# A change to a kernel

A Trainium2 kernel in Tile. Each change is traced through the code before it is run; then its result is given, and at the end why.

## The inputs

From the reference program:

~~~python
D_MODEL = 1024
BATCH = 1
SEQ = 512
DEPTH = 2
DEC_BATCH = 8
DEC_SEQ = 16
PAST_LEN = 512
CHUNK = 64
LEFT_CHUNKS = 8
BAND_LEFT = LEFT_CHUNKS * CHUNK
BAND = BAND_LEFT + CHUNK
N_HEADS = 16
HEAD_DIM = D_MODEL // N_HEADS
CONV_WIDTH = 31
CONV_HIST = CONV_WIDTH - 1
FFN_HIDDEN = -(-8 * D_MODEL // (3 * 256)) * 256
REL_CLIP = 128
N_REL = 2 * REL_CLIP + 1
N_A_LAYERS = DEPTH // 2
N_B_LAYERS = DEPTH - N_A_LAYERS
EPS = 1e-6
NEG_INF = -1e30
kernel_name = "yoco_conformer_chunk_band_attention_stream_step"
_drawn_inputs = setup_inputs
def setup_inputs(seed: int = 0) -> dict:
    key = jax.random.key(seed)
    ks = jax.random.split(key, 32)
    D, F, HD = D_MODEL, FFN_HIDDEN, N_HEADS * HEAD_DIM
    cache_rows = min(BAND_LEFT, PAST_LEN)
    def nrm(k, shape, scale):
        return jax.random.normal(k, shape, jnp.float32) * scale
    return {
        "x_prompt": nrm(ks[0], (BATCH, SEQ, D), 1.0),
        "x_sample": nrm(ks[1], (DEC_BATCH, DEC_SEQ, D), 1.0),
        "cache_conv": nrm(ks[2], (N_A_LAYERS, DEC_BATCH, CONV_HIST, D), 0.5),
        "cache_k": nrm(ks[3], (DEC_BATCH, cache_rows, N_HEADS, HEAD_DIM), 1.0),
        "cache_v": nrm(ks[4], (DEC_BATCH, cache_rows, N_HEADS, HEAD_DIM), 1.0),
        "norm_conv": 1.0 + nrm(ks[5], (N_A_LAYERS, D), 0.01),
        "w_pw1": nrm(ks[6], (N_A_LAYERS, D, 2 * D), D ** -0.5),
        "b_pw1": nrm(ks[7], (N_A_LAYERS, 2 * D), 0.01),
        "w_dw": nrm(ks[8], (N_A_LAYERS, CONV_WIDTH, D), CONV_WIDTH ** -0.5),
        "b_dw": nrm(ks[9], (N_A_LAYERS, D), 0.01),
        "ln_g": 1.0 + nrm(ks[10], (N_A_LAYERS, D), 0.01),
        "ln_b": nrm(ks[11], (N_A_LAYERS, D), 0.01),
        "w_pw2": nrm(ks[12], (N_A_LAYERS, D, D), D ** -0.5),
        "b_pw2": nrm(ks[13], (N_A_LAYERS, D), 0.01),
        "norm_kv": 1.0 + nrm(ks[14], (D,), 0.01),
        "w_kv": nrm(ks[15], (D, 2 * HD), D ** -0.5),
        "norm_attn": 1.0 + nrm(ks[16], (N_B_LAYERS, D), 0.01),
        "w_q": nrm(ks[17], (N_B_LAYERS, D, HD), D ** -0.5),
        "w_o": nrm(ks[18], (N_B_LAYERS, HD, D), HD ** -0.5),
        "rel_bias": nrm(ks[19], (N_B_LAYERS, N_HEADS, N_REL), 0.2),
        "norm_ffn": 1.0 + nrm(ks[20], (DEPTH, D), 0.01),
        "w_ffn_in": nrm(ks[21], (DEPTH, D, 2 * F), D ** -0.5),
        "w_ffn_out": nrm(ks[22], (DEPTH, F, D), F ** -0.5),
        "norm_final": 1.0 + nrm(ks[23], (D,), 0.01),
    }
def setup_inputs(seed=0):
    import zlib
    import numpy as np
    out = dict(_drawn_inputs(seed))
    spreads = {}
    factors = {'norm_conv': 5.064,
     'b_pw1': 5.259,
     'b_dw': 3.99,
     'ln_g': 7.641,
     'ln_b': 7.876,
     'b_pw2': 4.632,
     'norm_kv': 23.48,
     'norm_attn': 33.34,
     'rel_bias': 10.666,
     'norm_ffn': 6.19,
     'norm_final': 33.823,
     'cache_k': 4.098,
     'cache_v': 8.0}
    for name, (base, spread) in spreads.items():
        noise = np.random.default_rng([zlib.crc32(name.encode()), seed]).standard_normal(out[name].shape)
        drawn = base * np.exp(spread * noise) if base else spread * noise
        out[name] = __import__('jax').numpy.asarray(drawn.astype(out[name].dtype))
    for name, factor in factors.items():
        out[name] = (out[name] * factor).astype(out[name].dtype)
    return out
~~~

## The kernel

This version passes the check below. Parts that the changes do not touch are left out, as marked.

~~~python
from contextlib import ExitStack, contextmanager, nullcontext
import concourse.bass as bass
import concourse.tile as tile
from concourse import mybir
from concourse._compat import with_exitstack
from concourse.masks import make_identity
F32 = mybir.dt.float32
F32R = mybir.dt.float32r
I32 = mybir.dt.int32
AF = mybir.ActivationFunctionType
ALU = mybir.AluOpType
PSUM = bass.MemoryType.PSUM
P = 128
D = 1024
KT = D // P
# ... lines 16 to 20 left out
T = 512
NB = 8
SB = 16
W = 31
HIST = W - 1
SEG = HIST + SB
NSC = NB * SEG
NPC = HIST + T + 2
RELW = 384
NT = T + NB * SB
EPS = 1e-6
# ... lines 32 to 38 left out
HP = 2000
CUT, LCUT = 8, (7, 5)
GAPS, GAPS1 = (1, 12, 2), (5, 3, 12, 4)
POOLED = 14, 21, 26, W
PO = {2: 0, 4: 1}
PL1 = (0, 2, 0, 0, 0, 0, 0, 0)
PL2 = (0, 0)
M2 = ((0, 1, 2, 3), (2, 3, 0, 1))
SQ = 'aaaaaaaa'
NB1 = 2
CVT = 4
HA = T + NB * SB - 320 - NB * SB
NXA, NXB = NB * SEG + HIST + HA, HIST + 320
SSQ = 'avavavaa'
SCUT = 8
CB, QB, KB = 8, 1, 1
NSTD = 3
NH = NT // 2
X11, X21, XT2, XT1, XT3, XT4, X22 = range(7)
NCH, CW = 3, 6
HIX = {X11: 0, X21: 1, XT1: 2, XT2: 3, XT3: 4, X22: 5, XT4: 6}
QORD = """50' a0 a1 10' 50" 10" 20 60' 30' 51' 60" 30" 51" 70 11 21 40 61 31 52 71 12 22 41 62 32 53 72
          13 23 42 63 33"""
# ... lines 62 to 68 stand in the diff
HELD, HELD2 = {(2, 0): 8}, {(2, 0): 18}
V_NCONV, V_BPW1, V_BDW, V_LNG, V_LNB, V_BPW2 = 0, 8, 24, 32, 40, 48
V_NKV, V_NATT, V_NFFN, V_NFIN, V_N = 56, 64, 72, 88, 96
V_DW, V_DW4, V_NDW = 0, KT * W, KT * W + KT * 32
@with_exitstack
def tile_trunk(ctx, tc, xT, vecs, hist, w_pw1, w_pw2, w_in0, w_out0, w_os0, w_in1, w_out1, w_os1,
               w_kq, w_v, w_o, rel, kc, vc, y_out, convp_out, convs_out, k_out, v_out):
    nc = tc.nc
    cst = ctx.enter_context(tc.tile_pool(name="cst", bufs=1))
    wp = ctx.enter_context(tc.tile_pool(name="wp", bufs=2))
    early = tps = ExitStack()
    xp = early.enter_context(tc.tile_pool(name="xp", bufs=1))
    w2 = early.enter_context(tc.tile_pool(name="w2", bufs=2, space=PSUM))
    uid = [0]
    split_end = [None]
    gr = list(GS)
    tw = [320]
    sqt = ["sq", "acc", 1]
    mm = tps.enter_context(tc.tile_pool(name="mm0", bufs=4, space=PSUM))
    tp = tps.enter_context(tc.tile_pool(name="tp0", bufs=2))
    def nm(s):
        uid[0] += 1
        return f"{s}_{uid[0]}"
    def mmt(n=512):
        return mm.tile([P, n], F32, tag="mm", name=nm("mm"))
    def w2t():
        return w2.tile([P, 1024], F32, tag="w2", name=nm("w2"))
    h = cst.tile([P, KT, NT], F32, name="h", tag="h")
    norm_end = {"xh": [], "n": [], "t": None}
    def load_x(g):
        g0, n = gr[g]
        for k in range(0, KT, 2):
            norm_end["x"] = nc.sync.dma_start(h[:, k:k + 2, g0:g0 + n], xT[g][:, k:k + 2, :]).ins
# ... lines 102 to 106 left out
    mhalf = cst.tile([P, 4], F32, name="mhalf", tag="mhalf")
    nc.gpsimd.memset(mhalf, -0.5)
    onec = cst.tile([P, 1], F32, name="onec", tag="onec")
    nc.gpsimd.memset(onec, 1.0 / D)
    hb1 = cst.tile([P, 2 * KT], F32, name="hb1", tag="hb1")
    nc.vector.tensor_scalar(out=hb1, in0=vec[:, V_BPW1:V_BPW1 + 2 * KT], scalar1=0.5,
                            scalar2=None, op0=ALU.mult)
    def col(base, i):
        return vec[:, base + i:base + i + 1]
    @contextmanager
    def behind(*ins):
        with ExitStack() as st:
            for i in ins:
                st.enter_context(tc.issue_after(i))
            yield
    def warm(n):
        pt = mmt()
        for _ in range(n):
            end = nc.tensor.matmul(pt[:, 0:P], ident, ident, start=True, stop=True)
        return end.ins
    def wsplit(src, k, n, parts=1, pool=0, cuts=1, gains=None, late=False, ties=()):
        raw = wp.tile([P, 2048], F32, tag="raw", name=nm("raw"))
        hi = wp.tile([P, 2048], F32R, tag="whi", name=nm("whi"))
        lo = wp.tile([P, 2048], F32R, tag="wlo", name=nm("wlo"))
        sz = k * n
        if parts > 1:
            nc.sync.dma_start(raw[:, :sz].rearrange("p (m c) -> p m c", m=parts), src)
        else:
            src = src if len(src.shape) == 2 else src.rearrange("p m c -> p (m c)")
            for i in range(cuts):
                a, b = sz * i // cuts, sz * (i + 1) // cuts
                with behind(norm_end["x"]) if cuts > 2 else nullcontext():
                    nc.sync.dma_start(raw[:, a:b], src[:, a:b])
        if gains is not None:
            for a, b, gain in gains:
                nc.scalar.activation(out=hi[:, a:b], in_=raw[:, a:b], func=AF.Copy, scale=gain)
                nc.vector.scalar_tensor_tensor(out=lo[:, a:b], in0=raw[:, a:b], scalar=gain,
                                               in1=hi[:, a:b].bitcast(F32), op0=ALU.mult,
                                               op1=ALU.subtract)
            return hi, lo
        def split():
            with tc.high_priority(offset=HP):
                for i in range(cuts):
# ... lines 150 to 156 stand in the diff
                            with behind(*tie):
                                eng.tensor_tensor(out=lo[:, a:b], in0=raw[:, a:b],
                                                  in1=hi[:, a:b].bitcast(F32), op=ALU.subtract)
            return hi, lo
        return split if late else split()
    def xsplit(src, hi, lo):
        split_end[0] = nc.scalar.activation(out=hi, in_=src, func=AF.Copy).ins
        norm_end["xh"].append(split_end[0])
        nc.vector.tensor_tensor(out=lo, in0=src, in1=hi.bitcast(F32), op=ALU.subtract)
    def new_xs(g):
        n = gr[g][1]
        return (xp.tile([P, KT, n], F32R, tag=f"xh{g}", name=nm("xh")),
                xp.tile([P, KT, n], F32R, tag=f"xl{g}", name=nm("xl")))
    def mm3(ps, wts, xs, first=True, stop=True):
        last = len(wts) - 1
        for i, ((wh, wl), (xh, xl)) in enumerate(zip(wts, xs)):
            nc.tensor.matmul(ps, wh, xh, start=(first and i == 0), stop=False)
            nc.tensor.matmul(ps, wl, xh, start=False, stop=False)
            end = nc.tensor.matmul(ps, wh, xl, start=False, stop=(stop and i == last))
        return end
    def square(s, n, eng="a", q=None):
        if q is None:
            q = tp.tile([P, tw[0]], F32, tag=sqt[0], name=nm("sq"))
        if eng == "a":
            norm_end["sq"] = nc.scalar.activation(out=q[:, :n], in_=s, func=AF.Square).ins
        else:
            e = nc.vector if eng == "v" else nc.gpsimd
            e.tensor_tensor(out=q[:, :n], in0=s, in1=s, op=ALU.mult)
        return q[:, :n]
    def tiles(n):
        return [min(t, n - P) for t in range(0, n, P)]
    mean_end = [None]
    def colmean(st, pieces, n, cut, tag, eng=nc.gpsimd, accp=None):
        nt = len(tiles(n))
        srcs = []
        prev = acc = None
        for s in pieces[:cut]:
            if prev is None:
                prev = s()
                continue
            if acc is None:
                acc = accp or tp.tile([P, tw[0]], F32, tag=sqt[1], name=nm("acc"), bufs=sqt[2])
            norm_end["acc"] = eng.tensor_tensor(out=acc[:, :n], in0=prev, in1=s(), op=ALU.add).ins
            prev = acc[:, :n]
        if prev is not None:
            srcs.append(lambda: prev)
        srcs += pieces[cut:]
        w = len(srcs)
        for k, f in enumerate(srcs):
            s = f()
            for t, a in enumerate(tiles(n)):
                mean_end[0] = nc.tensor.matmul(st[:, 512 + t * w + k:513 + t * w + k], s[:, a:a + P],
                                               onec, start=True, stop=True).ins
        r = tp.tile([P, 4], F32, tag=tag, name=nm(tag))
        if w > 1:
            nc.vector.tensor_reduce(out=r[:, :nt],
                                    in_=st[:, 512:512 + nt * w].rearrange("p (t k) -> p t k", k=w),
                                    op=ALU.add, axis=mybir.AxisListType.X)
            return r, r[:, :nt]
        return r, st[:, 512:512 + nt]
    norm_spread = [None]
    def spread(st, r, n, ins=False):
        for t, a in enumerate(tiles(n)):
            end = nc.tensor.matmul(st[:, a:a + P], r[:, t:t + 1].to_broadcast([P, P]), ident,
                                   start=True, stop=True)
        norm_spread[0] = end.ins
        return end.ins if ins else st[:, :n]
    def rsqrt(y, v):
        u = tp.tile([P, 4], F32, tag="rsu", name=nm("rsu"))[:, :y.shape[-1]]
        nc.vector.tensor_scalar(out=y.bitcast(I32), in0=v.bitcast(I32), scalar1=-0.5,
                                scalar2=1597463007.0, op0=ALU.mult, op1=ALU.add)
        nc.vector.tensor_scalar(out=v, in0=v, scalar1=-0.5, scalar2=None, op0=ALU.mult)
        for _ in range(3):
            nc.vector.tensor_tensor(out=u, in0=y, in1=y, op=ALU.mult)
            nc.vector.tensor_tensor(out=u, in0=u, in1=v, op=ALU.mult)
            nc.vector.scalar_tensor_tensor(out=y, in0=u, scalar=1.5, in1=y, op0=ALU.add,
                                           op1=ALU.mult)
    def rstd_bc(pieces, n, engs=SQ, cut=CUT, r2=None, eng=nc.gpsimd, newton=False,
                accp=None, sqs=None, hook=None):
        st = w2t()
        nt = len(tiles(n))
        r, v = colmean(st, [lambda s=s, e=e, i=i: square(s, n, e, sqs and sqs[i])
                         for i, (s, e) in enumerate(zip(pieces, engs))], n,
                       cut, "rst", eng, accp)
        norm_end["rst"] = nc.vector.tensor_scalar(out=r[:, :nt], in0=v, scalar1=EPS, scalar2=None,
                                                  op0=ALU.add).ins
        if r2 is None:
            r2 = tp.tile([P, 4], F32, tag="rst2", name=nm("rst2"))
        if newton:
            rsqrt(r2[:, :nt], r[:, :nt])
        else:
            norm_end["pow"] = nc.gpsimd.tensor_tensor(out=r2[:, :nt], in0=r[:, :nt],
                                                      in1=mhalf[:, :nt], op=ALU.pow).ins
        if hook:
            hook()
        return spread(st, r2, n), r2
# ... lines 253 to 269 stand in the diff
            xsplit(t[:, :n], xh[:, k, :], xl[:, k, :])
        return xh, xl, None, None
    def rms_late(g, gain, engs=SQ, cut=CUT):
        n = gr[g][1]
        xh, xl = new_xs(g)
        for k in range(KT):
            src = hp(g, k)
            if gain is not None:
                t = tp.tile([P, tw[0]], F32, tag="n1", name=nm("n1"), bufs=NB1)
                nc.vector.tensor_scalar(out=t[:, :n], in0=src, scalar1=col(gain, k),
                                        scalar2=None, op0=ALU.mult)
                src = t[:, :n]
            xsplit(src, xh[:, k, :], xl[:, k, :])
        rt = cst.tile([P, 4], F32, tag=f"rt{g}", name=nm("rt"))
        with tc.high_priority(offset=HP):
            bc, _ = rstd_bc([hp(g, k) for k in range(KT)], n, engs, cut, rt,
                            nc.vector if g else nc.gpsimd)
        b = xp.tile([P, n], F32, tag=f"bc{g}", name=nm("bc"))
        nc.scalar.activation(out=b, in_=bc, func=AF.Copy)
        return xh, xl, b, rt
    def xk(x, ks):
        return [(x[0][:, k, :], x[1][:, k, :]) for k in ks]
    def ffn(l, w_in, w_out, w_os, tail, hf, lead=(), b0=None):
        nonlocal w2, mm, tp
        def fpool(name, bufs, **kw):
            return hf.enter_context(tc.tile_pool(name=f"{name}{l}", bufs=bufs, reuse_waits="tile",
# ... lines 296 to 298 left out
        def new_x(i):
            for t, v in ("H", XH), ("L", XL):
                v[i] = xo.tile([P, 4, NH], F32R, name=nm(f"X{t}{i}"), tag=f"X{t}{i}")
# ... lines 302 to 305 left out
        tp = fpool("tp1", 2)
        wx = fpool("wx", 2)
        lead, put_end = list(lead), [None, None]
        def ties():
# ... lines 310 to 312 left out
        sqt[:] = "t3", "t2", 2
        tw[0] = NH
        sub, add, mult = ALU.subtract, ALU.add, ALU.mult
        def two(i, dt=F32R):
            return hpf.tile([P, 2, NH], dt, tag=f"d{i}", name=nm("hid"))
        def one(i, dt=F32R):
            return hpf.tile([P, NH], dt, tag=f"o{i}", name=nm("hid"))
        def put(hi, lo, src):
            put_end[1] = nc.scalar.activation(out=hi, in_=src, func=AF.Copy).ins
            put_end[0] = nc.vector.tensor_tensor(out=lo, in0=src, in1=hi.bitcast(F32), op=sub).ins
        def cut(w, o, src):
# ... lines 324 to 326 left out
            return wp.tile([P, 2048], F32, tag="raw", name=nm("raw"))
# ... lines 328 to 334 left out
        def slot():
            turn[0] += 1
            hi, lo, o = slots[(turn[0] - 1) % len(slots)]
            return (hi, lo), o
        def w_std(src, small):
            raw = wraw()
# ... lines 341 to 353 left out
        def w_seven(src, out=False):
            n = src.shape[-1] // 4
            raw, ws = wraw(), {}
# ... lines 357 to 373 left out
        def product(pt, w, xs, first, ks=None):
            (hi, lo), o0 = w
            n = len(xs)
            for k in ks or range(n):
                xh, xl = xs[k]
                c = slice(o0 + k * P, o0 + k * P + P)
                for i, (wt, v) in enumerate(((hi[:, c], xh), (lo[:, c], xh), (hi[:, c], xl))):
                    last = nc.tensor.matmul(pt, wt, v, start=(first and k == i == 0),
# ... lines 382 to 452 left out
        def seven(src, sink, before):
# ... lines 454 to 463 left out
            t2 = keep("t2", pa)
# ... lines 465 to 469 left out
            def after(i):
                if i == 0:
                    last = xproduct(pa, ws[XT4], XT4, False)
                    sink(0, t1, pa)
                else:
                    last = xproduct(pe, ws[X22], X22, False)
# ... lines 476 to 480 left out
        def out_chunk(c, HH, HL, after):
# ... lines 482 to 486 left out
            def go(i, u, part):
# ... lines 488 to 490 left out
                b, x, first, half, row = prod[i]
# ... lines 492 to 503 left out
            last = []
# ... lines 505 to 511 left out
        def stats(half):
            bc, _ = rstd_bc([h[:, k, half * NH:half * NH + NH] for k in range(KT)], NH, SQ, 6, None,
# ... lines 514 to 535 left out
        with tc.high_priority(offset=HP):
# ... lines 537 to 563 left out
        with tc.high_priority(offset=HP):
# ... lines 565 to 574 left out
        with tc.high_priority(offset=HP):
# ... lines 576 to 578 left out
        after = idle
# ... lines 580 to 590 left out
        for jj, hid in enumerate(hids):
# ... lines 592 to 595 left out
        for m0 in (0, 4):
            raw, w = wraw(), wbig[m0 // 4]
            nc.sync.dma_start(raw.rearrange("p (m c) -> p m c", m=4),
                              w_out[m0:m0 + 4].rearrange("m p c -> p m c"))
            with tc.high_priority(offset=HP):
                for o in range(0, 2048, 1024):
                    cut(w, o, raw[:, o:o + 1024])
            done += [(m0 + i, [(w[0][:, b:b + P], w[1][:, b:b + P])
                               for b in range(512 * i, 512 * i + 512, P)]) for i in range(4)]
        def products():
            for g0, n in tail:
                for m, w in done:
                    pt = mmt()
                    step = mm3(pt[:, :n], w,
                               [[x.rearrange("p a n -> p (a n)")[:, g0:g0 + n] for x in t]
                                for t in hids])
                    with tc.high_priority(offset=HP):
                        nc.vector.tensor_tensor(out=h[:, m, g0:g0 + n], in0=pt[:, :n],
                                                in1=h[:, m, g0:g0 + n], op=add)
                    yield step.ins
            hs.close()
            yield
        def spare(i):
            t = xo.tile([P, 4, NH], F32, name=nm("spare"), tag=f"XH{i}")
            return t.rearrange("p a n -> p (a n)")
        return spare, products()
    cv = early
    cp = cv.enter_context(tc.tile_pool(name="cp", bufs=1))
    dr = cv.enter_context(tc.tile_pool(name="dr", bufs=2, space=bass.MemoryType.DRAM))
    dwv = cp.tile([P, V_NDW], F32, name="dwv", tag="dwv")
    def load_hist(c0, c1):
        nc.sync.dma_start(gs[:, c0:c1], hist[:, c0:c1])
    def dcol(i):
        return dwv[:, i:i + 1]
    gall = cp.tile([P, KT, NSC + NPC], F32, name="gall", tag="gall")
    gs = gall[:, :, 0:NSC].rearrange("p k (s w) -> p k s w", w=SEG)
    gp = gall[:, :, NSC:]
    nc.gpsimd.memset(gp[:, :, 0:HIST], 0.0)
    nc.gpsimd.memset(gp[:, :, HIST + T:], 0.0)
    i4 = cst.tile([P, 32], F32, name="i4", tag="i4")
# ... lines 636 to 693 stand in the diff
            if u < v:
                nc.scalar.activation(out=y[g][:, c, u - g * NH:v - g * NH], in_=src[:, u - o:v - o],
                                     **kw)
    def taps(c, part, j):
        if part:
            return gp[:, c, j:j + T]
        return gs[:, c, :, j:j + SB]
    def conv(items):
        st = w2t()
        chains = []
        for i, (c, part) in enumerate(items):
            dst = st[:, i * 512:i * 512 + (T if part else NB * SB)]
            chains.append((c, part, dst, iter(range(W))))
        return chains, lambda: [to_y(c, NB * SB * part, dst.shape[-1], dst, func=AF.Copy)
                                for c, part, dst, _ in chains]
    def conv_taps(chains, limit):
        for i in range(W):
            for c, part, dst, js in chains:
                j = next(js, None) if i < limit.get((c, part), W) else None
                if j is None:
                    continue
                src = taps(c, part, j)
                if not part:
                    dst = dst.rearrange("p (s w) -> p s w", w=SB)
                wj = dcol(V_DW + c * W + j)
                if j == 0:
                    nc.vector.tensor_scalar(out=dst, in0=src, scalar1=wj, scalar2=col(V_BDW, c),
                                            op0=ALU.mult, op1=ALU.add)
                else:
                    tap_end[0] = nc.vector.scalar_tensor_tensor(
                        out=dst, in0=src, scalar=wj, in1=dst, op0=ALU.mult, op1=ALU.add).ins
    def pool_taps(c, acc, js):
        for j in js:
            wj = dcol(V_DW + c * W + j)
            pr = acc if j == 0 else cp.tile([P, T], F32, tag="cvt", name=nm("cvt"), bufs=CVT)
            nc.scalar.activation(out=pr, in_=taps(c, 1, j), func=AF.Identity, scale=wj,
                                 **({} if j else {"bias": col(V_BDW, c)}))
            if j:
                nc.gpsimd.tensor_tensor(out=acc, in0=acc, in1=pr, op=ALU.add)
    def conv_pool(c):
        acc = cp.tile([P, T], F32, tag="ca", name=nm("ca"))
        ends = POOLED if c else (W,)
        pool_taps(c, acc, range(ends[0]))
        return (lambda: to_y(c, NB * SB, T, acc, func=AF.Copy),
                [lambda a=a, b=b: pool_taps(c, acc, range(a, b)) for a, b in zip(ends, ends[1:])])
    def conv_load(c):
        w4 = w4t().rearrange("p (a b) -> p a b", a=32)
        nc.gpsimd.tensor_tensor(
            out=w4, in0=i4[:, None, :].to_broadcast([P, 32, 32]),
            in1=dwv[:, V_DW4 + 32 * c:V_DW4 + 32 * c + 32].unsqueeze(2).to_broadcast([P, 32, 32]),
            op=ALU.mult)
        return w4
    def conv_shift(c, tag, c0, n, late=False):
        nt = NXA if tag == "a" else NXB
        sc = dr.tile([P, nt], F32, tag="s" + tag, name=nm("s" + tag), bufs=3)[:, 0:n]
        store_end[0] = nc.sync.dma_start(sc, gall[:, c, c0:c0 + n]).ins
        return (lambda: conv_read(sc, tag, n, nt)) if late else conv_read(sc, tag, n, nt)
# ... lines 751 to 758 left out
        pt = mmt()
# ... lines 760 to 774 left out
        to_y(c, o, n, pt, func=AF.Identity, bias=col(V_BDW, c))
    def conv_ln(g, after=None):
# ... lines 777 to 786 left out
        end = spread(mu, r, n, True)
# ... lines 788 to 790 left out
        sq = xp.tile([P, KT, n], F32, tag="xl1", name=nm("sql"))
# ... lines 792 to 794 left out
        st = w2t()
        hold = []
        acc = None
        for i in range(KT):
# ... lines 799 to 802 left out
            if acc is None:
                acc = tp.tile([P, tw[0]], F32, tag=sqt[1], name=nm("acc"), bufs=sqt[2])
# ... lines 805 to 808 left out
        nt = len(tiles(n))
        nc.vector.tensor_scalar(out=r[:, :nt], in0=v, scalar1=EPS, scalar2=None, op0=ALU.add)
        r2 = tp.tile([P, 4], F32, tag="rst2", name=nm("rst2"))
# ... lines 812 to 815 left out
        bc = st[:, :n]
        z = new_xs(g)
        with tc.high_priority(offset=HP * (1 - g)):
            for c in range(KT):
                yc = y[g][:, c, :]
                nc.vector.tensor_tensor(out=yc, in0=yc, in1=bc, op=ALU.mult)
                s = cp.tile([P, T], F32, tag="cvt", name=nm("cvt"), bufs=CVT)[:, :n]
                nc.scalar.activation(out=s, in_=yc, func=AF.Silu, scale=col(V_LNG, c),
                                     bias=col(V_LNB, c))
# ... lines 825 to 831 left out
    def staged_ln():
        ln, convs = conv_ln(0), last_convs()
        for gap in GAPS + (None,):
            with behind(conv_end[0], tap_end[0]):
                next(ln, None)
            if callable(pws[KT, 1]):
                with behind(norm_end["acc"], glu_end[0]):
                    pws[KT, 1] = pws[KT, 1]()
            with tc.issue_after(conv_end[0]):
                for _ in convs if gap is None else range(gap):
                    if gap is not None:
                        next(convs)
    def pw2(g, z):
        n = gr[g][1]
        for m2 in M2[g]:
            if (KT, m2) not in pws:
                with tc.issue_after(read_end[0]):
                    pws[KT, m2] = wsplit(w_pw2[m2], 16, P, pool=PL2[g],
                                         ties=(sum_end[0],) if m2 == M2[0][3] and not g else ())
            wh, wl = pws[KT, m2]
            if m2 < 2:
                del pws[KT, m2]
            pair = [mmt()[:, :n], mmt()[:, :n]]
            both = m2 == M2[0][0] and g == 0
            def part(i, ks):
                conv_end[0] = mm3(pair[i], [(wh[:, (i * 8 + k) * P:(i * 8 + k + 1) * P],
                                             wl[:, (i * 8 + k) * P:(i * 8 + k + 1) * P])
                                            for k in ks], xk(z, ks), ks[0] == 0,
                                  ks[-1] == KT - 1).ins
            if both:
                for k in range(KT):
                    part(0, range(k, k + 1))
                    part(1, range(k, k + 1))
                    yield
            else:
                for i in range(2):
                    for k in range(0, KT, 2):
                        part(i, range(k, k + 2))
                        yield
            for i in range(2):
                m = 2 * m2 + i
                pt = pair[i]
                nc.vector.scalar_tensor_tensor(out=hp(g, m), in0=pt[:, :n], scalar=col(V_BPW2, m),
                                               in1=hp(g, m), op0=ALU.add, op1=ALU.add)
    zs, x4s, copies, held, pool_rest = {}, {}, [], [], []
# ... lines 877 to 883 stand in the diff
            w = pws.get(c) or wsplit(w_pw1[c], 16, P, pool=PL1[c], cuts=2)
            pws[c + 1] = wsplit(w_pw1[c + 1], 16, P)
            load_hist(c, c + 1)
            glu(c, 0, *w)
# ... lines 888 to 905 stand in the diff
                read = conv_shift(c, "a", 0, NSC if op == "D" else NXA, True)
                if c + 2 == KT:
                    pws[KT, 0] = wsplit(w_pw2[0], 16, P, late=True)
                    with tc.issue_after(store_end[0]):
                        pws[KT, 1] = wsplit(w_pw2[1], 16, P, late=True)
                x4s[c] = [w4, read(), None]
                with tc.issue_after(store_end[0]):
                    nc.sync.dma_start(convs_out[:, c], gs[:, c])
            if op != "E":
                glu(c, 1, *pws[c])
                if op != "D":
                    x4s[c][2] = conv_shift(c, "b", NSC + HA, NXB, c + 1 == KT)
        elif op == "d":
            chains, copy = conv([(int(arg[i + 1]), int(arg[i] == "p"))
                                 for i in range(0, len(arg), 2)])
            copies.append(copy)
            conv_taps(chains, HELD)
            held.extend(chains)
        elif op == "e":
            with behind(gate_end[0], glu_end[0]):
                conv_taps(held, HELD2)
                pool_rest.pop(0)()
                x4s[KT - 1][0] = conv_load(KT - 1)
                pws[KT, 0] = pws[KT, 0]()
        elif op == "f":
            with behind(gate_end[0], glu_end[0]):
                conv_taps(held, {})
        elif op == "u":
            with tc.issue_after(glu_end[0]):
                pool_rest.pop(0)()
        elif op == "k":
            with tc.issue_after(glu_end[0]):
                copies.pop(0)()
        elif op == "q":
            copy, rest = conv_pool(c)
            copies.append(copy)
# ... lines 942 to 946 left out
        elif op in "SAB":
            for _ in conv_pe(c, op):
                pass
        elif op == "s":
            nc.sync.dma_start(convp_out, gp[:, :, T:T + HIST])
        elif op == "n":
            staged_ln()
        elif op == "m":
            ln, products = conv_ln(1, sum_end[0]), pw2(0, zs[0])
            for gap in GAPS1:
                for _ in range(gap):
                    with tc.issue_after(conv_end[0]):
                        next(products)
                with tc.issue_after(conv_end[0]):
                    next(ln, None)
            while next(products, 0) is None:
# ... lines 963 to 969 left out
    bw = ctx.enter_context(tc.tile_pool(name="bw", bufs=1)).tile([P, NH], F32, name="bw", tag="bw")
    hf = ExitStack()
    for _ in ffn(0, w_in0, w_out0, w_os0, GR, hf)[1]:
# ... lines 973 to 975 left out
    tw[0] = 384
# ... lines 977 to 979 left out
    xp = early.enter_context(tc.tile_pool(name="xp1", bufs=1, reuse_waits="tile"))
    w2 = early.enter_context(tc.tile_pool(name="w2c", bufs=2, space=PSUM, reuse_waits="tile"))
    mm = tps.enter_context(tc.tile_pool(name="mm3", bufs=4, space=PSUM, reuse_waits="tile"))
    tp = tps.enter_context(tc.tile_pool(name="tp2", bufs=2, reuse_waits="tile"))
    xs = [rms_late(0, None), rms_late(1, None)]
# ... lines 985 to 1006 left out
    for b in range(4):
        for hh in range(2):
            r0 = b * 32 + hh * 16
# ... lines 1010 to 1037 left out
    GKQ = [((2 * k + t) * P, (2 * k + t + 1) * P, col(base, k))
           for t, base in enumerate((V_NKV, V_NATT)) for k in range(KT)]
    GV = [(k * 256, (k + 1) * 256, col(V_NKV, k)) for k in range(KT)]
# ... lines 1041 to 1058 left out
    def proj_kq(p):
        wh, wl = wsplit(w_kq[p], 16, P, gains=GKQ)
# ... lines 1061 to 1079 left out
    def proj_v(r):
        wh, wl = wsplit(w_v[r], 8, 256, gains=GV)
        VT = ap.tile([P, 5, 256], F32, tag="vt", name=nm("vt"), bufs=2)
        vts[r] = VT
        for tt in range(5):
# ... lines 1085 to 1091 left out
            nc.scalar.activation(out=VT[:, tt, :], in_=pt[:, :256], func=AF.Copy,
                                 scale=xs[g][3][:, c0 // P:c0 // P + 1])
# ... lines 1094 to 1098 left out
        for _ in range(2):
            for gen in gens:
                next(gen)
    def proj_o(r):
        wh, wl = wsplit(w_o[r], 16, P)
# ... lines 1104 to 1112 left out
    def head_a(p, hh):
# ... lines 1114 to 1119 left out
        st = w2t()
# ... lines 1121 to 1127 left out
        for to in (r, ro):
# ... lines 1129 to 1133 left out
        for i in ORD:
# ... lines 1135 to 1137 left out
            ps = st[:, 640:896] if i == 1 else wide[:, o:o + n]
# ... lines 1139 to 1241 left out
    def halves(r, tiles, adds):
        wh, wl = wsplit(w_o[r], 16, P)
# ... lines 1244 to 1255 left out
    for p in range(NP):
# ... lines 1257 to 1263 left out
        ha, sa, pt, ps = {}, {}, {}, {}
# ... lines 1265 to 1293 left out
    for _ in range(KT):
        next(fin)
    with tc.high_priority(offset=HP):
        sqs = xp.tile([P, KT, 384], F32, tag="xl1", name=nm("sqs")).rearrange("p a n -> p (a n)")
        acc, r = sqs[:, KT * NH:(KT + 1) * NH], sqs[:, (KT + 1) * NH:(KT + 1) * NH + 8]
        for k in range(KT):
            sq = square(h[:, k, 0:NH], NH, "a", sqs[:, k * NH:(k + 1) * NH])
# ... lines 1301 to 1303 left out
    for _ in range(MEAN_AT):
        next(fin)
    with tc.issue_after(half_end[0]), tc.high_priority(offset=HP):
        st, nt = w2t(), len(tiles(NH))
        for t, c in enumerate(tiles(NH)):
            end = nc.tensor.matmul(st[:, 512 + t:513 + t], acc[:, c:c + P], onec, start=True,
# ... lines 1310 to 1316 left out
    with tc.issue_after(half_end[0]), tc.high_priority(offset=HP):
        end = spread(st, r[:, 4:8], NH, True)
# ... lines 1319 to 1326 left out
    spare, products = ffn(1, w_in1, w_out1, w_os1, ((256, 384), (0, 256)), hf,
                                     [(split_end[0], i) for i in (adds[1], adds[3], adds[5], sq_end)] +
                                     [(eps_end,)] * 2,
                                     b0=bw)
# ... lines 1331 to 1333 left out
    def fill():
        pt = mmt()
        for _ in range(WARM_END):
            end = nc.tensor.matmul(pt[:, 0:P], ident, ident, start=True, stop=True)
# ... lines 1338 to 1343 left out
        acc[g], bsb[g], sq[g] = cols[8], cols[9], []
# ... lines 1345 to 1351 left out
    def sums(g, st):
        ts = tiles(GR[g][1])
        srcs = [acc[g]] + sq[g]
        for i, q in enumerate(srcs):
            for t, c in enumerate(ts):
                end = nc.tensor.matmul(st[:, 384 + len(srcs) * t + i:385 + len(srcs) * t + i],
# ... lines 1358 to 1369 left out
    def spreads(g, st):
# ... lines 1371 to 1374 left out
        end = spread(sb, rs[g], n, True)
        nc.scalar.activation(out=bsb[g], in_=sb[:, :n], func=AF.Copy)
        return end
    def scaled(g):
        g0, n = GR[g]
        for k in range(KT):
# ... lines 1381 to 1383 left out
            else:
                nc.scalar.activation(out=hp(g, k), in_=hp(g, k), func=AF.Copy,
                                     scale=col(V_NFIN, k))
# ... lines 1387 to 1389 left out
        if not g:
            for i, k in enumerate(YORD):
                eng = nc.scalar if i % 2 else nc.sync
                eng.dma_start(y_out[:, k, g0:g0 + n], h[:, k, g0:g0 + n])
    acc, bsb, bcs, sq, rs = {}, {}, {}, {}, {}
    last = [next(products) for _ in range(KT)][-1:]
    sts = {1: w2t()}
    with tc.high_priority(offset=HP):
        squares(1)
    for _ in range(2):
        behind_last(lambda: next(products))
    with tc.high_priority(offset=HP):
        behind_last(lambda: sums(1, sts[1]))
    for _ in range(2):
        behind_last(lambda: next(products))
    with tc.high_priority(offset=HP):
        behind_last(lambda: spreads(1, sts[1]))
        scaled(1)
    for _ in range(KT - 4):
        behind_last(lambda: next(products))
    next(products)
    with tc.high_priority(offset=HP):
        squares(0)
        st = mmt()
# ... lines 1414 to 1418 left out
def kernel(**inputs):
# ... lines 1420 to 1427 left out
    xs = feat(a["x_sample"].reshape(NB * SB, D))
# ... lines 1429 to 1440 left out
    t = mtiles(a["w_pw1"][0], KT)
    w_pw1 = np.stack([t[:KT], t[KT:]], axis=2).reshape(KT, P, 2048)
# ... lines 1443 to 1465 left out
    ins = {"xa": xT[:, :, :NH], "xb": xT[:, :, NH:], "vecs": vecs, "hist": hist,
           "w_pw1": w_pw1, "w_pw2": w_pw2, "w_in0": ffn[0], "w_out0": ffn[1], "w_os0": ffn[2],
           "w_in1": ffn[3], "w_out1": ffn[4], "w_os1": ffn[5], "w_kq": w_kq, "w_v": w_v, "w_o": w_o, "rel": rel, "ck": ck, "cv": cv}
    ins = {k: np.ascontiguousarray(v) for k, v in ins.items()}
# ... lines 1470 to 1489 left out
    ns = NB * SB
# ... lines 1491 to 1498 left out
~~~

## The check

Each version is built for the chip and then run in the instruction-level simulator with its race detector on. The run must end, and the outputs must be finite and agree with the reference within bounds. A version can fail by a data race, a semaphore race, a deadlock, NaN or inf, wrong values, a read of memory that it has not written, or a refusal by the build. The simulator fills memory that was never written with NaN and refuses most reads of bytes that still belong to an earlier tile. Tile gives a tile its slot at its first write; tiles of one tag take their slots in the order in which the code first writes them, while other ready work may be reordered; a deadlock over slots is found when the kernel is built.

## Change 1, to the kernel above

~~~diff
--- before.py
+++ after.py
@@ -62,7 +62,7 @@
 BO = "a0 s0 a1 s1 b0 b1 t0 p0 c0 t1 c1"
 BL = "a0 s0 o2 a1 o2 s1 o2 t0 o2 b0 b1 o2 c0 t1 o2 c1 o2 p0 o2"
 SSQ1 = 'aaaaaaaa'
-WARM = 30, 9, 5, 5
+WARM = 9, 5, 2
 LNO = ((0, 1, 4, 5, 6, 3, 2, 7), (0, 1, 4, 2, 3, 5, 6, 7))
 PLAN = ("a0 y x1 b0 b1 q0 dp1s0 c2 ds1p2 D3 C4 S3 q3 C5 E6 u S4 A4 F6 u k ds2 B4 E7 e S5 A5 F7 f k k k S6 A6 "
         "S7 A7 n s0 m w1")
@@ -150,7 +150,8 @@
                     a, b = sz * i // cuts, sz * (i + 1) // cuts
                     tie = ties[i] if isinstance(ties, list) else ties
                     with behind(*tie):
-                        nc.scalar.activation(out=hi[:, a:b], in_=raw[:, a:b], func=AF.Copy)
+                        norm_end["whi"] = nc.scalar.activation(out=hi[:, a:b], in_=raw[:, a:b],
+                                                               func=AF.Copy).ins
                     c = b - (b - a) * pool // 4
                     for eng, a, b in ((nc.vector, a, c), (nc.gpsimd, c, b)):
                         if a < b:
@@ -253,17 +254,11 @@
     def hp(g, k):
         g0, n = gr[g]
         return h[:, k, g0:g0 + n]
-    def rms(g, gain, engs=SQ, cut=CUT, eng=nc.gpsimd, hold=None, hook=None):
+    def normal(g, gain, bc):
         n = gr[g][1]
-        bc, _ = rstd_bc([hp(g, k) for k in range(KT)], n, engs, cut, None, eng,
-                        accp=hold and hold(), hook=hook)
         xh, xl = new_xs(g)
-        if WARM[2 + g]:
-            with behind(norm_spread[0]):
-                warm(WARM[2 + g])
         for k in range(KT):
-            t = hold() if hold and k < 2 else tp.tile([P, tw[0]], F32, tag="n1", name=nm("n1"),
-                                                       bufs=NB1)
+            t = tp.tile([P, tw[0]], F32, tag="n1", name=nm("n1"), bufs=NB1)
             norm_end["n"].append(nc.vector.scalar_tensor_tensor(
                 out=t[:, :n], in0=hp(g, k), scalar=col(gain, k), in1=bc, op0=ALU.mult,
                 op1=ALU.mult).ins)
@@ -636,58 +631,114 @@
     nc.gpsimd.tensor_tensor(out=i4, in0=ident[:, 0:32], in1=ident[:, 32:64], op=ALU.add)
     for b in range(2, 4):
         nc.gpsimd.tensor_tensor(out=i4, in0=i4, in1=ident[:, 32 * b:32 * b + 32], op=ALU.add)
-    y = [cp.tile([P, KT, NH], F32, name=f"y{g}", tag=f"y{g}") for g in range(2)]
-    pws = {}
-    def first():
-        with behind(mean_end[0]):
-            warm(WARM[1])
-        pws[0] = wsplit(w_pw1[0], 16, P, cuts=4, pool=PL1[0],
-                        ties=[(norm_end["sq"], norm_end[e]) for e in ("acc", "acc", "rst", "rst")])
-    with tc.issue_after(warm(WARM[0])), tc.high_priority(offset=2 * HP):
-        xs = [rms(0, V_NCONV, SSQ, SCUT, nc.vector, hook=first), None]
-    pws[1] = wsplit(w_pw1[1], 16, P, cuts=4, pool=PL1[1],
-                    ties=(norm_end["sq"], norm_end["n"][3], norm_end["pow"]))
-    load_hist(0, 2)
+    ux = [cp.tile([P, KT, NH], F32R, name=f"ux{i}", tag=f"y{i}") for i in range(2)]
+    y = [None, None]
+    pws, xs, bcx = {}, [None, None], [None, None]
+    def tail_of(st, r, n):
+        nt = len(tiles(n))
+        norm_end["rst"] = nc.vector.tensor_scalar(out=r[:, :nt], in0=r[:, :nt], scalar1=EPS,
+                                                  scalar2=None, op0=ALU.add).ins
+        r2 = tp.tile([P, 4], F32, tag="rst2", name=nm("rst2"))
+        norm_end["pow"] = nc.gpsimd.tensor_tensor(out=r2[:, :nt], in0=r[:, :nt],
+                                                  in1=mhalf[:, :nt], op=ALU.pow).ins
+        return r2
+    with tc.high_priority(offset=2 * HP):
+        st0 = w2t()
+        tl = tiles(NH)
+        xl_end, end = [], warm(WARM[0])
+        for k in range(KT):
+            q = square(hp(0, k), NH, SSQ[k])
+            norm_end["uh"] = nc.scalar.activation(out=ux[0][:, k, :], in_=hp(0, k), func=AF.Copy,
+                                                  scale=col(V_NCONV, k)).ins
+            xl_end.append(nc.vector.scalar_tensor_tensor(
+                out=ux[1][:, k, :], in0=hp(0, k), scalar=col(V_NCONV, k),
+                in1=ux[0][:, k, :].bitcast(F32), op0=ALU.mult, op1=ALU.subtract).ins)
+            with tc.issue_after(end):
+                for t, a in enumerate(tl):
+                    end = nc.tensor.matmul(st0[:, 512 + t * KT + k:513 + t * KT + k], q[:, a:a + P],
+                                           onec, start=True, stop=True).ins
+            if k % 2:
+                with tc.issue_after(end):
+                    end = warm(WARM[1 + (k + 1 == KT)])
+        first_end = end
+        r0 = tp.tile([P, 4], F32, tag="rst", name=nm("rst"))
+        nc.vector.tensor_reduce(out=r0[:, :len(tl)],
+                                in_=st0[:, 512:512 + KT * len(tl)].rearrange("p (t k) -> p t k", k=KT),
+                                op=ALU.add, axis=mybir.AxisListType.X)
+        r0 = tail_of(st0, r0, NH)
+    pws[0] = wsplit(w_pw1[0], 16, P, cuts=4,
+                    ties=[(norm_end["sq"], xl_end[5]), (norm_end["uh"], xl_end[7])] +
+                    [(norm_end["uh"], norm_end["rst"])] * 2)
+    pws[1] = wsplit(w_pw1[1], 16, P, cuts=4, ties=(norm_end["uh"], norm_end["rst"]))
+    def spread0(last):
+        with tc.issue_after(last):
+            end = spread(st0, r0, NH, True)
+        bcx[0] = cp.tile([P, T], F32, tag="cvt", name=nm("cvt"), bufs=CVT)[:, :NH]
+        nc.scalar.activation(out=bcx[0], in_=st0[:, :NH], func=AF.Copy)
+        return end
+    half1 = []
+    def sums1(last):
+        st = w2t()
+        with behind(last, norm_end["whi"]):
+            r, v = colmean(st, [lambda k=k: square(hp(1, k), NH, "a") for k in range(KT)], NH, KT,
+                           "rst", nc.vector)
+        nc.vector.tensor_scalar(out=r[:, :3], in0=v, scalar1=EPS, scalar2=None, op0=ALU.add)
+        r2 = tp.tile([P, 4], F32, tag="rst2", name=nm("rst2"))
+        norm_end["pow"] = nc.gpsimd.tensor_tensor(out=r2[:, :3], in0=r[:, :3], in1=mhalf[:, :3],
+                                                  op=ALU.pow).ins
+        half1[:] = st, r2
+        return mean_end[0]
+    def spread1(last):
+        st, r2 = half1
+        with tc.issue_after(last):
+            end = spread(st, r2, NH, True)
+        xs[1] = normal(1, V_NCONV, st[:, :NH])
+        xs[0] = normal(0, V_NCONV, bcx[0])
+        return end
     nc.scalar.dma_start(dwv, vecs[:, V_N:])
     def w4t():
         return cp.tile([P, 1024], F32, tag="w4", name=nm("w4"), bufs=3)
     glu_end, gate_end, conv_end, sum_end, store_end, read_end, tap_end = ([None] for _ in range(7))
     def glu(c, g, wh, wl, mid=None):
-        glu_(c, g, wh, wl, mid)
+        glu_(c, g, wh, wl, mid or {}, None if mid is None else ux)
         if g == 0:
             nc.sync.dma_start(convs_out[:, c], gs[:, c])
-    def glu_(c, g, wh, wl, mid):
+    def glu_(c, g, wh, wl, mid, raw=None):
         n = gr[g][1]
-        ps = []
+        ps, last = [], first_end if c == 0 and raw else None
         for ab in range(2):
             pt = mmt()
-            mm3(pt[:, :n], [(wh[:, (ab * 8 + k) * P:(ab * 8 + k + 1) * P],
-                             wl[:, (ab * 8 + k) * P:(ab * 8 + k + 1) * P]) for k in range(KT)],
-                xk(xs[g], range(KT)))
+            for ks in (range(0, 4), range(4, KT)):
+                with tc.issue_after(last) if last else nullcontext():
+                    end = mm3(pt[:, :n], [(wh[:, (ab * 8 + k) * P:(ab * 8 + k + 1) * P],
+                                           wl[:, (ab * 8 + k) * P:(ab * 8 + k + 1) * P])
+                                          for k in ks],
+                              xk(raw or xs[g], ks), ks[0] == 0, ks[-1] == KT - 1)
+                if raw:
+                    last = mid.get((ab, ks[0]), lambda e: e)(end.ins)
             ps.append(pt[:, :n])
-            if mid and ab == 0:
-                mid()
         with tc.high_priority(offset=HP):
             t = tp.tile([P, tw[0]], F32, tag="t1", name=nm("t1"))
+            a = tp.tile([P, tw[0]], F32, tag="t2", name=nm("t2"))
+            if raw:
+                for i, out in enumerate((a, t)):
+                    nc.vector.tensor_tensor(out=out[:, :n], in0=ps[i], in1=bcx[0], op=ALU.mult)
+                ps = a[:, :n], t[:, :n]
             glu_end[0] = nc.scalar.activation(out=t[:, :n], in_=ps[1], func=AF.Tanh, scale=0.5,
                                               bias=hb1[:, KT + c:KT + c + 1]).ins
-            a = tp.tile([P, tw[0]], F32, tag="t2", name=nm("t2"))
             nc.scalar.activation(out=a[:, :n], in_=ps[0], func=AF.Identity, scale=0.5,
                                  bias=hb1[:, c:c + 1])
             ns = 0 if g else NB * SB
-            tie = [norm_end["n"][9]] if mid else []
             if g == 0:
-                with behind(*tie):
-                    nc.vector.scalar_tensor_tensor(
-                        out=gs[:, c, :, HIST:SEG],
-                        in0=t[:, :ns].rearrange("p (s w) -> p s w", w=SB),
-                        scalar=1.0, in1=a[:, :ns].rearrange("p (s w) -> p s w", w=SB),
-                        op0=ALU.add, op1=ALU.mult)
+                nc.vector.scalar_tensor_tensor(
+                    out=gs[:, c, :, HIST:SEG],
+                    in0=t[:, :ns].rearrange("p (s w) -> p s w", w=SB),
+                    scalar=1.0, in1=a[:, :ns].rearrange("p (s w) -> p s w", w=SB),
+                    op0=ALU.add, op1=ALU.mult)
             o = HIST + g * NH - NB * SB * g
-            with behind(*tie):
-                gate_end[0] = nc.vector.scalar_tensor_tensor(
-                    out=gp[:, c, o:o + n - ns], in0=t[:, ns:n], scalar=1.0, in1=a[:, ns:n],
-                    op0=ALU.add, op1=ALU.mult).ins
+            gate_end[0] = nc.vector.scalar_tensor_tensor(
+                out=gp[:, c, o:o + n - ns], in0=t[:, ns:n], scalar=1.0, in1=a[:, ns:n],
+                op0=ALU.add, op1=ALU.mult).ins
     def to_y(c, o, n, src, **kw):
         for g in range(2):
             u, v = max(o, g * NH), min(o + n, g * NH + NH)
@@ -877,7 +928,7 @@
     def step(op, arg):
         c = int(arg[-1]) if arg else 0
         if op == "a":
-            glu(c, 0, *pws[c])
+            glu(c, 0, *pws[c], mid={(0, 4): spread0})
         elif op == "b":
             glu(c, 1, *pws[c])
         elif op == "c":
@@ -888,18 +939,18 @@
             glu(c, 1, *w)
         elif op == "y":
             load_x(1)
+            load_hist(0, 2)
         elif op == "x":
-            def mid():
-                with behind(norm_end["xh"][2], norm_end["pow"]):
-                    xs[1] = rms(1, V_NCONV, SSQ1, 8, hold=w4t)
-            glu(1, 0, *pws[1], mid=mid)
+            glu(1, 0, *pws[1], mid={(0, 4): sums1, (1, 0): spread1})
+            for g in range(2):
+                y[g] = cp.tile([P, KT, NH], F32, name=f"y{g}", tag=f"y{g}")
         elif op in "CDEF":
             if op != "F":
                 load_hist(c, c + 1)
                 w4 = conv_load(c) if c + 1 < KT else None
                 if c + 1 < KT:
                     pws[c + 1] = wsplit(w_pw1[c + 1], 16, P, late=op == "E")
-                glu_(c, 0, *pws[c], None)
+                glu_(c, 0, *pws[c], {})
                 if op == "E" and c + 1 < KT:
                     with behind(gate_end[0], glu_end[0]):
                         pws[c + 1] = pws[c + 1]()
~~~

### Trace

1. The diff, in order.
 - `WARM` becomes `9, 5, 2`.
 - `wsplit` records the last hi activation in `norm_end["whi"]`.
 - `rms` becomes `normal(g, gain, bc)`, with no statistics of its own.
 - `ux[0]`, `ux[1]` take cp tags `y0`, `y1` as F32R, and `y` starts as `[None, None]`.
 - A new statistics loop writes `st0` (tag w2), and `tail_of`, `spread0`, `sums1`, `spread1` are added.
 - `bcx[0]` takes a `cvt` slot.
 - `load_hist(0, 2)` leaves the prologue.
 - `glu_` is cut into k halves with callbacks and a scaled path.
 - Op `a` gets `spread0`.
 - Op `y` now holds `load_hist(0, 2)`.
 - Op `x` gets `sums1` and `spread1`, and creates `y[g]`.

2. Statistics loop. `y` has NH = (512+128)/2 = 320 columns per half, and `tiles(320)` gives 0, 128, 192. For k=0 the matmuls write columns 512, 520, 528; for k=4, 516, 524, 532; for k=7, 519, 527, 535. The reduce reads 512 to 535 with `k=KT`, exactly the 24 written columns. Each matmul is its own group with `start=True, stop=True`, so a cleared has_written bit harms no sum. `onec` is 1/D, EPS is added once, and the power is -0.5. The statistics are right.

3. `warm` indices: k=1, 3, 5 use `WARM[1]`=5 and k=7 uses `WARM[2]`=2. The old `WARM[2 + g]` reader is removed. Each warm tile takes an `mm` slot that nobody reads, so it frees when its matmuls end. `first_end` is a TensorE instruction, and the halves of a0 are issued behind it. No cycle appears.

4. Operands of the `ux` writes: ScalarE Copy with a [P,1] scale into F32R, then VectorE `h*gain - hi`. Everything is in SBUF at start partition 0, so the two-input quadrant hazard does not arise. `mm3` uses wh·xh + wl·xh + wh·xl, so `ps` holds W·(gain·h). The factor missing is the per-token rstd.

5. Is that factor applied before the bias? `out = ps[i] * bcx[0]` runs for (a, ps[0]) and (t, ps[1]), then `ps = a, t` feeds Tanh and Identity with bias. One input is PSUM and one SBUF, which the Trainium skill's PSUM page permits (at most one tensor input from PSUM). `spread0` is called at (0, 4) of a0, traced before both multiplies; the values are right for c=0 and c=1.

6. Could slots deadlock? w2 has two: `st0` frees after the copy to `bcx[0]`; the tile from `sums1` frees after `normal(1)`. rst and rst2 each have two bufs for two tiles here. `cvt` has four: `bcx[0]` holds one until `normal(0)`, which is traced before q0 starts `pool_taps`. Nothing waits on a later release.

7. Tags `y0` and `y1`: `ux` is read by the a0 and x1 matmuls, and `cp.tile(... tag=f"y{g}")` runs after `glu(1, 0, ...)`. Its first writer is `to_y`, reached only from later ops. b0, b1 and c2 pass no `mid`, so `raw` is None and they read `xs`, which `spread1` has filled. The reuse is ordered.

8. Callback keys in x1: (0, 4) calls `sums1(end.ins)` and its `mean_end[0]` becomes `last`; (1, 0) calls `spread1`. `half1` is filled before it is unpacked. `load_x(1)` in `y` precedes x1, so `hp(1, k)` is written before the squares.

9. Moved history load: who writes `gs[:, 0, :, 0:HIST]` before its first read? `PLAN` starts "a0 y x1". Step a0 calls `glu(0, 0, ...)`. In it, `glu_` writes `gs[:, 0, :, HIST:SEG]`, that is columns 30 to 45 of each of 8 segments. Then `if g == 0: nc.sync.dma_start(convs_out[:, c], gs[:, c])` reads `gs[:, 0]`, all 46 columns of the 8 segments.

10. Other writers of those bytes: `gall` is allocated with no fill. The two memsets cover `gp[:, :, 0:HIST]` and `gp[:, :, HIST + T:]`, which lie past NSC = 368. The old prologue called `load_hist(0, 2)` before the plan; the new one calls it only in op `y`, after a0. `load_hist` is a plain `dma_start(gs[:, c0:c1], hist[:, c0:c1])`. So at a0, columns 0 to 29 of every segment of channel tile 0 have never been written: 8 × 30 = 240 elements per partition.

11. Could scheduling save it by hoisting the load? The load is traced after the store and after the gate write, and it overlaps both. Tile records a write-after-read edge and a write-after-write edge, so the load is held behind them. The unwritten read happens on every legal schedule.

12. A second consequence: the destination `gs[:, c0:c1]` spans all SEG columns. When `y` runs, it also replaces columns 30 to 45 of channel tile 0, the gate outputs that a0 just stored there, with the host's `hist` contents. Tap reads for c=0 would then use wrong sample columns. Channel tile 1 is unaffected, since y precedes x1, and later tiles call `load_hist(c, c + 1)` before their own glu. The plan's driver loop and the building of `hist` are left out; the store's missing history needs only the printed plan order.

13. Remaining places. The ties in the `wsplit` calls name ScalarE and VectorE instructions already traced, and `pool=0` gives an empty GpSimd range. In `sums1`, `behind(last, norm_end["whi"])` names instructions traced earlier. These close.

14. Weighing: the new arithmetic, slots and callbacks hold. The moved `load_hist(0, 2)` makes the a0 store of `convs_out[:, 0]` read history bytes never written, certain on every schedule and met before the later overwrite can spoil the convolution. The nature of the fault is a read of unwritten memory. The forecast is a failure by that read.

Verdict before the run: it reads memory that it has not written, or goes out of bounds (chance of passing: 4 in 100).

### Result

The version read memory that it had not written, or went out of bounds.

~~~text
RuntimeError: Attempt to read data for sbuf tensor gall_97 (id: 13) accessed memory that's partially uninitialized
~~~

## Trying a fix

Steps 9 to 12 found this. `gall_97` is `gall`, whose `gs[:, 0]` is stored to `convs_out` with 240 unwritten elements per partition. The repair must load channel tile 0 before its gate write, since a later load would overwrite that write; tile 1 can stay in `y`.

~~~diff
--- before.py
+++ after.py
@@ -929,4 +929,5 @@
         c = int(arg[-1]) if arg else 0
         if op == "a":
+            load_hist(c, c + 1)
             glu(c, 0, *pws[c], mid={(0, 4): spread0})
         elif op == "b":
@@ -940,5 +941,5 @@
         elif op == "y":
             load_x(1)
-            load_hist(0, 2)
+            load_hist(1, 2)
         elif op == "x":
             glu(1, 0, *pws[1], mid={(0, 4): sums1, (1, 0): spread1})
~~~

In `a0` the load now precedes the gate write and the store, so all 368 columns of channel tile 0 are written and columns 30 to 45 keep the gate values. Tile 1 is loaded in `y`, before `x1`. The two loads touch disjoint channel tiles and take no new space or slot. The remaining risk is a fault of the new statistics or tag reuse that the first message hid; the trace of those found none. Chance of passing: 85 in 100.

The patched version passed the check.

The run confirms the cause: with channel tile 0 loaded in `a0` and tile 1 in `y`, the build and simulator accept the version, though it was not run on a chip. The patch cures the fault. It gives up part of the move, since tile 0's history is again requested before `load_x(1)`, and it splits one load into two. Each hunk was run only together with the other.

## Why change 1 failed

The rule is in the check: a version can fail by a read of memory that it has not written. It decides the case because `glu` stores whole segments while `glu_` fills only `gs[:, c, :, HIST:SEG]`. Before the change, `load_hist(0, 2)` stood in the prologue, ahead of the plan, and supplied the rest for tiles 0 and 1.

A chip would be harmed too (not run): the history columns of `convs_out` for tile 0 would get whatever bytes SBUF held, and the taps of tile 0 would read wrong sample columns.

The trace in hindsight. The forecast was right, by the real cause. Steps 9 and 10 decided it: the full `gs[:, 0]` read, then the hunt for another writer of columns 0 to 29.

Step 6 has a false detail: "`bcx[0]` holds one until `normal(0)`". In x1, `spread1` calls `normal(0)` at key (1, 0), inside the matmul loop. The two multiplies by `bcx[0]` follow that loop, so they are its last readers. They still precede q0, so the slot finding stands.

Step 12's second fault was never shown by a run of its own, and it is absent from the patched version, whose tile 0 load precedes the gate write. The result settles the unwritten read, and the pass of the patched version bears out the new statistics, slots and callbacks. The left-out plan driver was not needed.

To carry over. When a load moves from a prologue into a step of a plan string, read the plan in order and find the first reader of any part of the region, and any write that the load would now overwrite. A store of a full segment also needs the columns that the compute step does not write.
